# A change to a kernel

A Trainium2 kernel in Tile. Each change is traced through the code before it is run; then its result is given, and at the end why.

## The inputs

From the reference program:

~~~python
D_MODEL = 1024
BATCH = 1
SEQ = 512
DEPTH = 1
MIX_WIDTH = D_MODEL
DIFF_WIDTH = MIX_WIDTH // 2
GMLP_WIDTH = MIX_WIDTH - DIFF_WIDTH
DIFF_HEADS = 4
DIFF_HEAD_DIM = DIFF_WIDTH // (2 * DIFF_HEADS)
QK_WIDTH = DIFF_HEADS * DIFF_HEAD_DIM
GMLP_GROUPS = 8
GMLP_GROUP_DIM = GMLP_WIDTH // GMLP_GROUPS
CHUNK = 128
Q_BLOCK = 128
IN_WIDTH = 4 * QK_WIDTH + DIFF_WIDTH + 2 * GMLP_WIDTH
N_EXPERTS = 32
TOP_K = 4
D_FF = D_MODEL
SWIGLU_LIMIT = 7.0
SWIGLU_ALPHA = 1.702
EXPERT_BLOCK = 128
LN_EPS = 1e-5
DEEPNORM_ALPHA = (2.0 * DEPTH) ** 0.25
DEEPNORM_BETA = (8.0 * DEPTH) ** -0.25
kernel_name = "hybrid_diffattn_gmlp_moe_deepnorm"
_first_inputs = setup_inputs
_narrow_inputs = setup_inputs
~~~

The reference program's inputs, by name, type and shape:

~~~text
x: float32 [1, 512, 1024]
w_in: float32 [1, 1024, 2560]
lambda_q1: float32 [1, 64]
lambda_k1: float32 [1, 64]
lambda_q2: float32 [1, 64]
lambda_k2: float32 [1, 64]
subln_g: float32 [1, 128]
gmlp_ln_g: float32 [1, 512]
gmlp_ln_b: float32 [1, 512]
w_spatial: float32 [1, 8, 128, 128]
b_spatial: float32 [1, 8, 128]
w_o: float32 [1, 1024, 1024]
ln1_g: float32 [1, 1024]
ln1_b: float32 [1, 1024]
w_router: float32 [1, 1024, 32]
b_router: float32 [1, 32]
w_up: float32 [1, 32, 1024, 2048]
b_up: float32 [1, 32, 2048]
w_down: float32 [1, 32, 1024, 1024]
b_down: float32 [1, 32, 1024]
ln2_g: float32 [1, 1024]
ln2_b: float32 [1, 1024]
~~~

## The kernel

This version passes the check below. Parts that the changes do not touch are left out, as marked.

~~~python
import math
from contextlib import ExitStack
import concourse.bass as bass
from concourse import mybir
from concourse._compat import with_exitstack
from concourse.masks import make_identity
F32 = mybir.dt.float32
# ... lines 8 to 13 stand in the diff
PSUM = bass.MemoryType.PSUM
S = 512
D = 1024
NT = 4
KT = 8
NE = 32
ALPHA = 2.0 ** 0.25
EPS = 1e-5
# ... lines 22 to 27 left out
RAW_BUFS = 6
RING_N = 5
# ... lines 30 to 32 left out
RSQRT_SEED = float(0x5F3759DF - (1 << 22) + (1 << 30))
# ... lines 34 to 44 left out
        for _ in range(max(2, (len(stacked) + len(mid)) // k // 2)):
# ... lines 46 to 49 left out
def moe_layer(ctx, tc, x, w_in, lambda_q1, lambda_k1, lambda_q2, lambda_k2, subln_g, gmlp_ln_g,
# ... lines 51 to 54 left out
    psp = ctx.enter_context(tc.tile_pool(name="ps", bufs=1, space=PSUM))
    PG = psp.tile([128, 1024], F32, name="PG")
    PL = psp.tile([128, 1024], F32, name="PL")
    PD = psp.tile([128, 1024], F32, name="PD")
    X0 = psp.tile([128, 512], F32, name="X0")
    X1 = psp.tile([128, 512], F32, name="X1")
    xb = [X0, X1]
    count = {}
    def nxt(kind, n):
        count[kind] = count.get(kind, -1) + 1
        return count[kind] % n
    def xbank():
# ... lines 67 to 74 stand in the diff
            n *= v
        a = t[0:p, off:off + n]
        if len(shape) == 2:
            a = a.rearrange("p (a b) -> p a b", a=shape[0])
# ... lines 79 to 85 stand in the diff
    small = [0]
    def sm(*shape, p=128, dt=F32):
        n = 1
        for v in shape:
            n *= v
        o = small[0]
        small[0] += n
        assert small[0] <= SMALL_WORDS, small
        a = view(SM, o, *shape, p=p)
        return a if dt is F32 else a.bitcast(dt)
# ... lines 96 to 121 stand in the diff
    def load_part(g, j, parts):
        if g not in wraw:
            wraw[g] = view(raw_tile(), 0, 8, 512)
        n = 8 // parts
        nc.sync.dma_start(wraw[g][:, j * n:(j + 1) * n], win_v[:, j * n:(j + 1) * n, COL[g]:COL[g] + 512])
    def load_group(g, parts=2):
        for j in range(parts):
            load_part(g, j, parts)
    nc.sync.dma_start(xs[:, 0], x2[0:128])
    load_part("v", 0, 4)
    for i in range(1, NT):
# ... lines 133 to 140 stand in the diff
    ones = view(t_const, 128, 128)
    nc.gpsimd.memset(ones, 1.0)
    maskneg = view(t_const, 0, 128)
# ... lines 144 to 149 stand in the diff
    tri_str = view(t_const, 384, 128)
    nc.gpsimd.affine_select(out=tri_str, in_=ones, pattern=[[1, 128]], base=0,
                            channel_multiplier=-1, compare_op=OP.is_gt, fill=0.0)
    iota = words("iota", 128)
# ... lines 154 to 156 left out
    pcol = sm(1)
    nc.gpsimd.iota(pcol, pattern=[[0, 1]], base=0, channel_multiplier=1,
                   allow_small_or_imprecise_dtypes=True)
    xTh = view(BC, 0, 8, 512)
    xTl = view(BC, 4096, 8, 512)
    xs_v = xs.rearrange("p i (q k) -> p i q k", k=8)
    half_banks = [PD[:, 0:512], PD[:, 512:1024], X0, X1]
    for i in range(NT):
        ts_ = slice(i * 128, (i + 1) * 128)
        for hf in range(2):
            pt = half_banks[(2 * i + hf) % 4].rearrange("p (k t) -> p k t", k=4)
            for k in range(4):
# ... lines 169 to 186 stand in the diff
            for i in range(NT):
                ts_ = slice(i * 128, (i + 1) * 128)
                for kk in range(2):
                    kt = 2 * j + kk
                    nc.tensor.matmul(banks[i], xTh[:, kt, ts_], wh[:, kk], start=(kt == 0), stop=False)
                    nc.tensor.matmul(banks[i], xTh[:, kt, ts_], wl[:, kk], start=False, stop=False)
# ... lines 193 to 227 stand in the diff
    nc.vector.tensor_tensor(lprod[:, 1], lamv[:, 2], lamv[:, 3], op=OP.mult)
    nc.vector.tensor_reduce(lsum, lprod, axis=AX.X, op=OP.add)
    nc.scalar.activation(lsum, lsum, AF.Exp)
    nc.vector.scalar_tensor_tensor(nlam, lsum[:, 1:2], LAMBDA_INIT, lsum[:, 0:1],
# ... lines 232 to 377 stand in the diff
        if s == 0:
            return slice(FIXED_EXPERT, FIXED_EXPERT + 1)
        return bass.ds(nc.sync.value_load(eid[0:1, s:s + 1], min_val=0, max_val=NE - 1), 1)
    wu_l = w_up[0].rearrange("e (p k) f -> e p k f", p=128)
# ... lines 382 to 384 left out
    def load_up(e, part, heavy):
        raw = raw_tile()
        if heavy:
            dst = raw.rearrange("p (k g f) -> p k g f", k=8, g=2)
            for g in range(2):
                nc.sync.dma_start(dst[:, :, g], wu_h[e, :, :, g, part].rearrange("o p k f -> (o p) k f"))
        else:
            dst = raw.rearrange("p (k f) -> p k f", k=2)
            nc.sync.dma_start(dst, wu_l[e, :, part * 2:part * 2 + 2].rearrange("o p k f -> (o p) k f"))
        return raw
    def load_down(e, part, heavy):
        raw = raw_tile()
        if heavy:
            src = wd_h[e, :, :, part]
            dst = raw.rearrange("p (k f) -> p k f", k=8)
        else:
            src = wd_l[e, :, part * 4:part * 4 + 4]
# ... lines 402 to 409 stand in the diff
    st1 = sm(2, 6)
    mv1 = sm(2)
    nv1, rs1, t1 = sm(1), sm(1), sm(1)
    lg = view(t_r, 384, 2, 32)
    mx8 = sm(4, 8)
    ix8 = view(t_r, 448, 4, 8).bitcast(U32)
    nmx = sm(4)
    gs4 = sm(4)
    g4 = view(t_r, 480, 4, 4)
    idf = view(t_r, 496, 4, 4)
    t_k2 = words("k2", 1024)
# ... lines 421 to 424 left out
    G = view(t_r, 256, 4, 32)
    xrs = []
    for i in range(2):
        xrs.append(view(W, i * 1024, 1024))
# ... lines 429 to 444 stand in the diff
            nc.vector.bn_stats(st_[:, c], tv[:, c])
        nc.vector.bn_aggr(mv_, st_)
        nc.vector.tensor_scalar(nv_, mv_[:, 1:2], EPS, -0.5, op0=OP.add, op1=OP.mult)
        rsqrt(rs_, nv_, t_)
        nc.vector.scalar_tensor_tensor(t, t, mv_[:, 0:1], g, op0=OP.subtract, op1=OP.mult)
        nc.vector.scalar_tensor_tensor(t, t, rs_, b, op0=OP.mult, op1=OP.add)
    x1v = x1.rearrange("p i (q k) -> p i q k", k=8)
    def ln1_route(i, P):
        xr = xrs[i % 2]
        if i >= 2:
            nc.sync.dma_start(xr, x2[i * 128:(i + 1) * 128])
# ... lines 456 to 462 stand in the diff
                nc.tensor.transpose(tp[:, k], x1v[:, i, :, hf * 4 + k], ident)
            (nc.scalar.copy if hf == 0 else nc.vector.tensor_copy)(x1T[:, hf * 4:hf * 4 + 4], tp)
        lp = xbank()[:, 0:32]
        for k in range(KT):
            nc.tensor.matmul(lp, x1T[:, k], wr[:, k], start=(k == 0), stop=(k == 7))
        lgi = lg[:, i % 2]
        nc.vector.tensor_tensor(lgi, lp, brb, op=OP.add)
# ... lines 470 to 500 left out
    nc.vector.tensor_tensor(bmask[:, 0:3], bge[:, 0:3], bge[:, 1:4], op=OP.subtract)
    nc.vector.tensor_copy(bmask[:, 3:4], bge[:, 3:4])
    nc.vector.tensor_reduce(ecol, bge[:, 1:4], axis=AX.X, op=OP.add)
    nc.vector.scalar_tensor_tensor(ecol, ecol, -32.0, pcol, op0=OP.mult, op1=OP.add)
    for (dst, src) in ((ccol, ecol), (crow, e32)):
        nc.vector.tensor_scalar(dst, src, float(FIXED_EXPERT), 1e6, op0=OP.is_equal, op1=OP.mult)
        nc.vector.tensor_tensor(dst, dst, src, op=OP.subtract)
    cj = sm(1)
    ncj = sm(1)
    nc.vector.tensor_scalar_add(cj, pcol, float(S))
# ... lines 511 to 517 stand in the diff
        prev = P
    ln1_route(NT - 1, prev)
    for part in range(2, 4):
        raw_of[(0, "u", part)] = load_up(slot_expert(0), part, False)
    t_rt = raw_tile()
    rtn = [0]
    def rt(*shape, p=128):
        n = 1
        for v in shape:
# ... lines 527 to 534 left out
        rows = slice(b * 32, (b + 1) * 32)
# ... lines 536 to 543 left out
    def list_cols(lp, rows, dst=None):
# ... lines 545 to 590 left out
    nc.vector.tensor_reduce(rank, cmp_, axis=AX.X, op=OP.add)
# ... lines 592 to 617 left out
    tb = tokc.unsqueeze(2).to_broadcast([128, 4, 32])
# ... lines 619 to 622 left out
    nc.vector.scalar_tensor_tensor(R[:, :, :, 3], gsv, 1.0 / SWIGLU, R[:, :, :, 2].bitcast(F32),
                                   op0=OP.mult, op1=OP.subtract)
    onehot = words("p64", 32, F32R)
    nc.vector.tensor_copy(onehot, P4)
    heavy = [r for r in range(1, NE) if capacity(r) > 128]
    onehot_h = words("p64h", 2 * len(heavy), F32R).rearrange("p (g s) -> p g s", g=2)
# ... lines 629 to 635 stand in the diff
    nc.vector.tensor_scalar_add(braw[64:128], braw[64:128], 1.0)
    bup = words("bup", 1024, F32R)
    nc.scalar.copy(bup, braw)
    for b in (1, 3):
        rows = slice(b * 32, (b + 1) * 32)
        nc.vector.tensor_tensor(bup[rows], braw[rows], bup[rows].bitcast(F32), op=OP.subtract)
    oh = view(words("oh", 512, F32R), 0, 4, 128)
    t_xy = words("k2", 1024)
    ys.append(t_xy)
    def list_mask(s, blk, rows):
        for i in range(NT):
# ... lines 647 to 653 left out
    def transpose_half(dst, src, hf, rows):
        sv = src.rearrange("p (q k) -> p q k", k=8)
        tp = xbank()[:, 0:4 * rows].rearrange("p (k t) -> p k t", k=4)
# ... lines 657 to 673 left out
    class Slot:
        def __init__(self, s):
            self.s = s
            self.nblk = (capacity(s) + 127) // 128
            self.rows = capacity(s) // self.nblk
            self.stacked = self.rows <= 64
            self.down_psum = PD
            assert not self.stacked or self.rows == 64
            self.lists, self.xg, self.xT, self.aT, self.y = [], [], [], [], []
        def mask(self, b):
            list_mask(self.s, b, self.rows)
        def fetch(self, b):
            idx, gt, _ = list_rows(self.s, self.rows)
# ... lines 687 to 692 left out
        def t_a(self, b, hf):
            if hf == 0:
                self.aT.append(t_buf(self.rows))
            transpose_half(self.aT[b], act2[b][0:self.rows], hf, self.rows)
        def bias(self, P, gl, c0, start=True):
            ks = slice(gl * 64, gl * 64 + 64)
            nc.tensor.matmul(P, onehot[ks, self.s:self.s + 1].to_broadcast([64, self.rows]), bup[ks, c0:c0 + 512],
                             start=start, stop=False)
        def bias_h(self, P, gl, q):
            v = onehot_h[:, gl, self.s - heavy[0]:self.s - heavy[0] + 1].to_broadcast([128, self.rows])
            nc.tensor.matmul(P[:, gl * 256:gl * 256 + 256], v, bup[:, q * 256:q * 256 + 256], start=False, stop=False)
        def stacked_mm(self, P, T, k, hi, lo, first, last):
            both = T[:, k]
            for c in range(2):
# ... lines 707 to 721 stand in the diff
            def mm(*hl):
                for n, P in enumerate(Ps):
                    for c in range(2):
                        cs = slice(c * 512, (c + 1) * 512)
                        nc.tensor.matmul(P[0:64, cs], low_ident[64:128], hl[n][64:128, cs], start=False, stop=True)
            return copies, mm
        def act(self, q):
            if self.nblk == 1:
                r_ = slice(0, self.rows)
                return act2[0][r_], PG[r_], PL[r_]
            P = (PG, PL)[q % 2].rearrange("p (b n) -> p b n", b=2)
# ... lines 733 to 740 left out
        def out_a(self, hf):
# ... lines 742 to 744 left out
            else:
                if hf == 0:
                    self.y = [y_buf(), y_buf()]
                P = (PD, PL)[hf].rearrange("p (b n) -> p b n", b=2)
                for b in range(2):
                    nc.scalar.activation(self.y[b][:, hf * 512:hf * 512 + 512], P[:, b], AF.Copy,
                                         scale=self.lists[b][1])
# ... lines 752 to 754 left out
        def up_chunks(self):
            out_ = []
            if self.stacked:
                for kt in range(KT):
                    for gl in range(2):
                        def mm(hi, lo, kt=kt, gl=gl):
                            P = (PG, PL)[gl]
# ... lines 762 to 765 left out
                        def src(t, kt=kt, gl=gl):
# ... lines 767 to 769 left out
            elif self.nblk == 1:
                for kt in range(KT):
                    for gl in range(2):
                        P = (PG, PL)[gl][0:self.rows]
# ... lines 774 to 867 left out
    for hf in range(2):
# ... lines 869 to 872 left out
        P = (PD, PG, PL, PD)[i]
# ... lines 874 to 893 left out
    for (_, c0), (r1, c1) in zip(CAP_STEPS, CAP_STEPS[1:]):
# ... lines 895 to 899 left out
    nc.vector.tensor_reduce(nbc, gts, axis=AX.X, op=OP.add)
# ... lines 901 to 932 left out
    L = RING_N
# ... lines 934 to 936 left out
    def at(c, f, lead=L):
# ... lines 938 to 946 left out
        last = {}
# ... lines 948 to 963 left out
    for n, sl in enumerate(slots):
        nb = sl.nblk
        c0 = where[(n - 2, "u", 8 if nb == 1 else 2)] if n >= 2 else 0
# ... lines 967 to 987 left out
        for hf in range(nb):
# ... lines 989 to 994 left out
    def emit_splits(c, upto):
        while emitted[0] < min(upto, len(stream)):
            key, (part, src, shape, _), last = stream[emitted[0]]
            if key is None:
                if part > c:
                    return
                ready[emitted[0]] = src()
            else:
                ready[emitted[0]] = split_ring(src(raw_of[key + (part,)]), *shape)
            emitted[0] += 1
            if last:
# ... lines 1006 to 1011 stand in the diff
            emit_splits(c, c + 1)
            stream[c][1][3](*ready.pop(c))
            emit_splits(c + 1, limit(c + 1))
            for _, f in events.pop(c, []):
                f()
        for c in sorted(events):
            for _, f in events[c]:
                f()
    itm = sm(9)
# ... lines 1021 to 1029 left out
    with tc.For_i(0, trips, 1) as it:
# ... lines 1031 to 1053 left out
        def transposed(dst, src):
            sv = src.rearrange("p (q k) -> p q k", k=8)
            for hf in range(2):
                tp = xb[hf].rearrange("p (k t) -> p k t", k=4)
# ... lines 1058 to 1061 left out
        for c in range(4):
            P = (PG, PL)[c // 2][:, (c % 2) * 512:(c % 2) * 512 + 512]
# ... lines 1064 to 1070 left out
        nc.scalar.activation(sg, g, AF.Sigmoid, scale=SWIGLU)
# ... lines 1072 to 1080 left out
        nc.scalar.activation(y, PD, AF.Copy, scale=gt)
# ... lines 1082 to 1096 left out
def kernel(**inputs):
# ... lines 1098 to 1104 left out
    for name in _INS:
        a = _np.ascontiguousarray(inputs[name])
        arrays[f"in_{name}_dram"] = a
        args.append(nc.dram_tensor(f"in_{name}_dram", a.shape, _mybir.dt.from_np(a.dtype), kind="ExternalInput").ap())
    for i, (shape, dtype) in enumerate(_OUTS):
        dt = _mybir.dt.from_np(_np.dtype(dtype))
        args.append(nc.dram_tensor(f"out_{i}_dram", shape, dt, kind="ExternalOutput").ap())
# ... lines 1112 to 1116 left out
~~~

## The check

Each version is built for the chip and then run in the instruction-level simulator with its race detector on. The run must end, and the outputs must be finite and agree with the reference within bounds. A version can fail by a data race, a semaphore race, a deadlock, NaN or inf, wrong values, a read of memory that it has not written, or a refusal by the build. The simulator fills memory that was never written with NaN and refuses most reads of bytes that still belong to an earlier tile. Tile gives a tile its slot at its first write; tiles of one tag take their slots in the order in which the code first writes them, while other ready work may be reordered; a deadlock over slots is found when the kernel is built.

## Change 1, to the kernel above

~~~diff
--- before.py
+++ after.py
@@ -8,6 +8,7 @@
 F32R = mybir.dt.float32r
 I32 = mybir.dt.int32
 U32 = mybir.dt.uint32
+BF16 = mybir.dt.bfloat16
 AF = mybir.ActivationFunctionType
 OP = mybir.AluOpType
 AX = mybir.AxisListType
@@ -67,8 +68,9 @@
         return xb[nxt("x", 2)]
     def words(tag, n, dt=F32, bufs=1):
         return pool.tile([128, n], dt, tag=tag, bufs=bufs, name=f"{tag}_{nxt('tile', 1 << 30)}")
-    def raw_tile(dt=F32):
-        return words("raw", 4096, dt, bufs=RAW_BUFS)
+    def raw_tile(dt=F32, at=None):
+        j = nxt("raw", RAW_BUFS) if at is None else at
+        return words(f"raw{j}", 4096, dt)
     def view(t, off, *shape, p=128):
         n = 1
         for v in shape:
@@ -79,7 +81,7 @@
         elif len(shape) == 3:
             a = a.rearrange("p (a b c) -> p a b c", a=shape[0], b=shape[1])
         return a
-    ring = words("ring", RING_N * 2048, F32R)
+    ring = [words(f"ring{j}", 2048, F32R) for j in range(RING_N)]
     BC = words("bc", 8192, F32R)
     W = words("w", 6144)
     SM = words("small", SMALL_WORDS)
@@ -96,26 +98,36 @@
     def split_to(hi, lo, src, eng=nc.vector):
         nc.scalar.copy(hi, src)
         eng.tensor_tensor(lo, src, hi.bitcast(F32), op=OP.subtract)
+    ring_n = [3]
+    def ring_next():
+        return ring[nxt("ring", ring_n[0])]
+    def ring_new(j, dt=F32R):
+        ring[j] = words(f"ring{j}", 2048, dt)
+        return ring[j]
     def split_ring(src, *shape, eng=nc.vector):
-        o = nxt("ring", RING_N) * 2048
-        hi = view(ring, o, *shape)
-        lo = view(ring, o + 1024, *shape)
+        e = ring_next()
+        hi = view(e, 0, *shape)
+        lo = view(e, 1024, *shape)
         split_to(hi, lo, src, eng)
         return hi, lo
-    def rsqrt(y, nvh, t):
+    def rsqrt_steps(y, nvh, t):
         one = nvh.shape[-1] == 1
-        nc.vector.tensor_single_scalar(t.bitcast(I32), nvh.bitcast(I32), 1, op=OP.logical_shift_right)
-        nc.vector.tensor_scalar(y.bitcast(I32), t.bitcast(I32), -1.0, RSQRT_SEED, op0=OP.mult, op1=OP.add)
+        steps = [lambda: nc.vector.tensor_single_scalar(t.bitcast(I32), nvh.bitcast(I32), 1, op=OP.logical_shift_right),
+                 lambda: nc.vector.tensor_scalar(y.bitcast(I32), t.bitcast(I32), -1.0, RSQRT_SEED, op0=OP.mult,
+                                                 op1=OP.add)]
         for _ in range(3):
             if one:
-                nc.vector.scalar_tensor_tensor(t, y, nvh, y, op0=OP.mult, op1=OP.mult)
+                steps.append(lambda: nc.vector.scalar_tensor_tensor(t, y, nvh, y, op0=OP.mult, op1=OP.mult))
             else:
-                nc.vector.tensor_tensor(t, y, y, op=OP.mult)
-                nc.vector.tensor_tensor(t, t, nvh, op=OP.mult)
-            nc.vector.scalar_tensor_tensor(y, t, 1.5, y, op0=OP.add, op1=OP.mult)
+                steps.append(lambda: nc.vector.tensor_tensor(t, y, y, op=OP.mult))
+                steps.append(lambda: nc.vector.tensor_tensor(t, t, nvh, op=OP.mult))
+            steps.append(lambda: nc.vector.scalar_tensor_tensor(y, t, 1.5, y, op0=OP.add, op1=OP.mult))
+        return steps
+    def rsqrt(y, nvh, t):
+        for f in rsqrt_steps(y, nvh, t):
+            f()
     x2 = x[0]
     xs = view(raw_tile(), 0, 4, 1024)
-    t_hh = raw_tile()
     win_v = w_in[0].rearrange("(p k) f -> p k f", p=128)
     COL = {"q": 0, "k": 512, "v": 1024, "gu": 1536, "gv": 2048}
     wraw = {}
@@ -133,8 +145,27 @@
         nc.sync.dma_start(xs[:, i], x2[i * 128:(i + 1) * 128])
     for j in range(1, 4):
         load_part("v", j, 4)
+    load_group("gv")
+    gln = view(words("k2", 1024), 0, 2, 512)
+    nc.sync.dma_start(gln[:, 0], gmlp_ln_g.partition_broadcast(128))
+    nc.sync.dma_start(gln[:, 1], gmlp_ln_b.partition_broadcast(128))
+    t_lam = words("bup", 1024)
+    lamv = view(t_lam, 0, 4, 64)
+    for n, v in enumerate((lambda_q1, lambda_k1, lambda_q2, lambda_k2)):
+        nc.sync.dma_start(lamv[:, n], v.partition_broadcast(128))
+    gcol = sm(1)
+    nc.sync.dma_start(gcol, subln_g.rearrange("o e -> e o"))
+    bsp = sm(8)
+    nc.sync.dma_start(bsp, b_spatial[0].rearrange("g t -> t g"))
+    wsraw = view(W, 2048, 8, 128)
+    nc.sync.dma_start(wsraw, w_spatial[0].rearrange("g t s -> t g s"))
     load_group("q")
     load_group("k")
+    t_r = words("r", 512)
+    wr = view(t_r, 0, 8, 32)
+    nc.sync.dma_start(wr, w_router[0].rearrange("(p k) e -> p k e", p=128))
+    brb = sm(32)
+    nc.sync.dma_start(brb, b_router.partition_broadcast(128))
     ident = words("ident", 128)
     make_identity(nc, ident)
     t_const = words("oh", 512)
@@ -144,6 +175,10 @@
     nc.gpsimd.memset(maskneg, 0.0)
     nc.gpsimd.affine_select(out=maskneg, in_=maskneg, pattern=[[-1, 128]], base=0,
                             channel_multiplier=1, compare_op=OP.is_ge, fill=-1e30)
+    ident_b = words("lowid", 128, BF16)
+    nc.gpsimd.tensor_copy(ident_b, ident)
+    mask_b = words("zeros", 128, BF16)
+    nc.gpsimd.tensor_copy(mask_b, maskneg)
     tri_inc = view(t_const, 256, 128)
     nc.gpsimd.affine_select(out=tri_inc, in_=ones, pattern=[[1, 128]], base=0,
                             channel_multiplier=-1, compare_op=OP.is_ge, fill=0.0)
@@ -169,18 +204,16 @@
                 nc.tensor.transpose(pt[:, k], xs_v[:, i, :, hf * 4 + k], ident)
             ks = slice(hf * 4, hf * 4 + 4)
             split_to(xTh[:, ks, ts_], xTl[:, ks, ts_], pt)
-    def proj_T(g, banks):
-        for j in range(4):
-            wh, wl = split_ring(wraw[g][:, 2 * j:2 * j + 2], 2, 512)
-            for kk in range(2):
-                kt = 2 * j + kk
-                for c in range(4):
-                    cs = slice(c * 128, (c + 1) * 128)
-                    nc.tensor.matmul(banks[c], wh[:, kk, cs], xTh[:, kt], start=(kt == 0), stop=False)
-                    nc.tensor.matmul(banks[c], wh[:, kk, cs], xTl[:, kt], start=False, stop=False)
-                for c in range(4):
-                    cs = slice(c * 128, (c + 1) * 128)
-                    nc.tensor.matmul(banks[c], wl[:, kk, cs], xTh[:, kt], start=False, stop=(kt == 7))
+    def proj_T(g, c0, banks, j):
+        wv = wraw[g].rearrange("p k (c h f) -> p k h c f", c=2, h=2)
+        wh, wl = split_ring(wv[:, 2 * j:2 * j + 2, c0], 2, 2, 128)
+        for kk in range(2):
+            kt = 2 * j + kk
+            for c in range(2):
+                nc.tensor.matmul(banks[c], wh[:, kk, c], xTh[:, kt], start=(kt == 0), stop=False)
+                nc.tensor.matmul(banks[c], wh[:, kk, c], xTl[:, kt], start=False, stop=False)
+            for c in range(2):
+                nc.tensor.matmul(banks[c], wl[:, kk, c], xTh[:, kt], start=False, stop=(kt == 7))
     def proj_N(g, banks):
         for j in range(4):
             wh, wl = split_ring(wraw[g][:, 2 * j:2 * j + 2], 2, 512)
@@ -193,35 +226,11 @@
                     nc.tensor.matmul(banks[i], xTl[:, kt, ts_], wh[:, kk], start=False, stop=(kt == 7))
     gl_banks = [PG[:, 0:512], PG[:, 512:1024], PL[:, 0:512], PL[:, 512:1024]]
     proj_N("v", gl_banks)
-    t_v = raw_tile(F32R)
+    t_v = raw_tile(F32R, 5)
     vh, vl = view(t_v, 0, 4, 512), view(t_v, 2048, 4, 512)
     for i in range(NT):
         split_to(vh[:, i], vl[:, i], gl_banks[i])
-    proj_T("q", half_banks)
-    t_q = raw_tile(F32R)
-    qTh, qTl = view(t_q, 0, 4, 512), view(t_q, 2048, 4, 512)
-    for c in range(4):
-        split_to(qTh[:, c], qTl[:, c], half_banks[c])
-    lamv = view(t_hh, 0, 4, 64)
-    for n, v in enumerate((lambda_q1, lambda_k1, lambda_q2, lambda_k2)):
-        nc.sync.dma_start(lamv[:, n], v.partition_broadcast(128))
-    wsraw = view(t_hh, 256, 8, 128)
-    nc.sync.dma_start(wsraw, w_spatial[0].rearrange("g t s -> t g s"))
-    gcol = sm(1)
-    nc.sync.dma_start(gcol, subln_g.rearrange("o e -> e o"))
-    bsp = sm(8)
-    nc.sync.dma_start(bsp, b_spatial[0].rearrange("g t -> t g"))
-    t_r = words("r", 512)
-    wr = view(t_r, 0, 8, 32)
-    nc.sync.dma_start(wr, w_router[0].rearrange("(p k) e -> p k e", p=128))
-    brb = sm(32)
-    nc.sync.dma_start(brb, b_router.partition_broadcast(128))
-    proj_T("k", gl_banks)
-    t_k = raw_tile(F32R)
-    kTh, kTl = view(t_k, 0, 4, 512), view(t_k, 2048, 4, 512)
-    for c in range(4):
-        split_to(kTh[:, c], kTl[:, c], gl_banks[c])
-    lprod = view(t_hh, 2304, 2, 64)
+    lprod = view(t_lam, 256, 2, 64)
     lsum = sm(2)
     nlam = sm(1)
     nc.vector.tensor_tensor(lprod[:, 0], lamv[:, 0], lamv[:, 1], op=OP.mult)
@@ -232,146 +241,326 @@
                                    op0=OP.subtract, op1=OP.subtract)
     gcol8 = sm(1)
     nc.vector.tensor_scalar_mul(gcol8, gcol, 1.0 - LAMBDA_INIT)
-    t_ws = raw_tile(F32R)
-    wsTh = view(t_ws, 0, 8, 128)
-    wsTl = view(t_ws, 1024, 8, 128)
-    wsm = view(t_hh, 1280, 8, 128)
+    proj_N("gv", half_banks)
+    wsTh = view(ring[3], 0, 8, 128)
+    wsTl = view(ring[3], 1024, 8, 128)
+    wsm = view(W, 3072, 8, 128)
     for half in range(2):
-        pt = xbank().rearrange("p (g t) -> p g t", g=4)
+        pt = (PL[:, 0:512], PL[:, 512:1024])[half].rearrange("p (g t) -> p g t", g=4)
         for g in range(4):
             nc.tensor.transpose(pt[:, g], wsraw[:, half * 4 + g], ident)
         nc.vector.tensor_tensor(wsm[:, half * 4:half * 4 + 4], pt,
                                 tri_inc.unsqueeze(1).to_broadcast([128, 4, 128]), op=OP.mult)
     split_to(wsTh, wsTl, wsm)
-    t_a = raw_tile(F32R)
-    aTh, aTl = view(t_a, 0, 4, 512), view(t_a, 2048, 4, 512)
-    load_group("gv")
-    load_group("gu")
-    oT = view(W, 4096, 4, 512)
-    mx = sm(4, 2)
-    ssum = sm(4, 2)
-    rs = sm(4, 2)
-    def scores(h):
-        for i in range(NT):
-            n = (i + 1) * 128
-            rows = slice((h % 2) * 64, (h % 2) * 64 + 64)
-            sc = PD.rearrange("p (b n) -> p b n", b=2)
-            qs = slice(i * 128, (i + 1) * 128)
-            for b in range(2):
-                c = 2 * b + h // 2
-                nc.tensor.matmul(sc[:, b, 0:n], qTh[rows, c, qs], kTh[rows, c, 0:n], start=True, stop=False)
-                nc.tensor.matmul(sc[:, b, 0:n], qTh[rows, c, qs], kTl[rows, c, 0:n], start=False, stop=False)
-                nc.tensor.matmul(sc[:, b, 0:n], qTl[rows, c, qs], kTh[rows, c, 0:n], start=False, stop=True)
-            nc.vector.tensor_tensor(sc[:, :, n - 128:n], sc[:, :, n - 128:n],
-                                    maskneg.unsqueeze(1).to_broadcast([128, 2, 128]), op=OP.add)
-            u = nxt("softmax", 4)
-            nc.vector.tensor_reduce(mx[:, u], sc[:, :, 0:n], axis=AX.X, op=OP.max)
-            nc.vector.tensor_scalar_mul(mx[:, u], mx[:, u], -0.125)
-            p = view(W, (u % 2) * 1024, 2, 512)
-            for b in range(2):
-                nc.scalar.activation(p[:, b, 0:n], sc[:, b, 0:n], AF.Exp, bias=mx[:, u, b:b + 1],
-                                     scale=0.125, accum_out=ssum[:, u, b:b + 1])
-            nc.vector.reciprocal(rs[:, u], ssum[:, u])
-            nc.vector.tensor_tensor(rs[:, u, 1:2], rs[:, u, 1:2], nlam, op=OP.mult)
-            nc.vector.tensor_scalar_mul(p[:, 0, 0:n], p[:, 0, 0:n], rs[:, u, 0:1])
-            nc.vector.scalar_tensor_tensor(p[:, 0, 0:n], p[:, 1, 0:n], rs[:, u, 1:2], p[:, 0, 0:n],
-                                           op0=OP.mult, op1=OP.add)
-            tp = xbank().rearrange("p (j t) -> p j t", j=4)
-            for j in range(i + 1):
-                nc.tensor.transpose(tp[:, j], p[:, 0, j * 128:(j + 1) * 128], ident)
-            split_to(aTh[:, 0:i + 1, qs], aTl[:, 0:i + 1, qs], tp[:, 0:i + 1])
-    def av(h):
-        o = xbank()
-        es = slice(h * 128, (h + 1) * 128)
-        for j in range(NT):
-            q = slice(j * 128, 512)
-            nc.tensor.matmul(o[:, q], vh[:, j, es], aTh[:, j, q], start=(j == 0), stop=False)
-            nc.tensor.matmul(o[:, q], vh[:, j, es], aTl[:, j, q], start=False, stop=False)
-            nc.tensor.matmul(o[:, q], vl[:, j, es], aTh[:, j, q], start=False, stop=(j == 3))
-        nc.scalar.copy(oT[:, h], o)
-    for h in range(4):
-        scores(h)
-        av(h)
-    zero = words("k2", 1024)
+    gvb = view(W, 2048, 4, 512)
+    t_vn = raw_tile(F32R, 1)
+    vnh, vnl = view(t_vn, 0, 4, 512), view(t_vn, 2048, 4, 512)
+    st = sm(4, 6)
+    mv = sm(4, 2)
+    nv4, rstd, t4 = sm(4), sm(4), sm(4)
+    for i in range(NT):
+        nc.scalar.activation(gvb[:, i], half_banks[i], AF.Gelu)
+        nc.vector.bn_stats(st[:, i], gvb[:, i])
+        nc.vector.bn_aggr(mv[:, i], st[:, i])
+    nc.vector.tensor_scalar(nv4, mv[:, :, 1], EPS, -0.5, op0=OP.add, op1=OP.mult)
+    rsqrt(rstd, nv4, t4)
+    for i in range(NT):
+        nc.vector.scalar_tensor_tensor(gvb[:, i], gvb[:, i], mv[:, i, 0:1], gln[:, 0], op0=OP.subtract, op1=OP.mult)
+        nc.vector.scalar_tensor_tensor(gvb[:, i], gvb[:, i], rstd[:, i:i + 1], gln[:, 1], op0=OP.mult, op1=OP.add)
+        split_to(vnh[:, i], vnl[:, i], gvb[:, i])
+    t_q = raw_tile(F32R, 0)
+    t_k = raw_tile(F32R, 2)
+    qTh, qTl = view(t_q, 0, 4, 512), view(t_q, 2048, 4, 512)
+    kTh, kTl = view(t_k, 0, 4, 512), view(t_k, 2048, 4, 512)
+    def proj_qk(g, c0, P, parts=range(4)):
+        th, tl = (qTh, qTl) if g == "q" else (kTh, kTl)
+        banks = [P[:, 0:512], P[:, 512:1024]]
+        for j in parts:
+            proj_T(g, c0, banks, j)
+            if j == 3:
+                for n in range(2):
+                    split_to(th[:, c0 + 2 * n], tl[:, c0 + 2 * n], banks[n])
+    proj_qk("q", 0, PG)
+    zb = gvb
+    for gg in range(2):
+        zt = [PL[:, 0:256], X0[:, 0:256], PL[:, 512:768], X1[:, 0:256]]
+        for g4 in range(4):
+            g = gg * 4 + g4
+            gs = slice(g * 64, (g + 1) * 64)
+            nc.tensor.matmul(zt[g4], wsTh[:, g], vnh[:, :, gs], start=True, stop=False)
+            nc.tensor.matmul(zt[g4], wsTh[:, g], vnl[:, :, gs], start=False, stop=False)
+            nc.tensor.matmul(zt[g4], wsTl[:, g], vnh[:, :, gs], start=False, stop=True)
+            nc.scalar.activation(zb[:, :, gs], zt[g4].rearrange("p (c d) -> p c d", c=4),
+                                 AF.Identity, bias=bsp[:, g:g + 1])
+    zero = words("bup", 1024)
     nc.gpsimd.memset(zero, 0.0)
     x1d = tc.dram_tile([S + 128, D], F32, name="x1d")
     accd = tc.dram_tile([S + 128, D], F32, name="accd")
     nc.sync.dma_start(x1d[S:S + 128], zero)
     nc.sync.dma_start(accd[S:S + 128], zero)
-    gln = view(words("bup", 1024), 0, 2, 512)
-    nc.sync.dma_start(gln[:, 0], gmlp_ln_g.partition_broadcast(128))
-    nc.sync.dma_start(gln[:, 1], gmlp_ln_b.partition_broadcast(128))
-    proj_N("gv", gl_banks)
-    gvb = view(W, 2048, 4, 512)
-    t_vn = raw_tile(F32R)
-    vnh, vnl = view(t_vn, 0, 4, 512), view(t_vn, 2048, 4, 512)
-    st = sm(4, 6)
-    mv = sm(4, 2)
-    nv4, rstd, t4 = sm(4), sm(4), sm(4)
-    for i in range(NT):
-        nc.scalar.activation(gvb[:, i], gl_banks[i], AF.Gelu)
-        nc.vector.bn_stats(st[:, i], gvb[:, i])
-        nc.vector.bn_aggr(mv[:, i], st[:, i])
-    nc.vector.tensor_scalar(nv4, mv[:, :, 1], EPS, -0.5, op0=OP.add, op1=OP.mult)
-    rsqrt(rstd, nv4, t4)
-    for i in range(NT):
-        nc.vector.tensor_scalar(gvb[:, i], gvb[:, i], mv[:, i, 0:1], rstd[:, i:i + 1],
-                                op0=OP.subtract, op1=OP.mult)
-        nc.vector.tensor_tensor(gvb[:, i], gvb[:, i], gln[:, 0], op=OP.mult)
-        nc.gpsimd.tensor_tensor(gvb[:, i], gvb[:, i], gln[:, 1], op=OP.add)
-        split_to(vnh[:, i], vnl[:, i], gvb[:, i])
-    zb = gvb
-    for gg in range(2):
-        zt = PD.rearrange("p (g n) -> p g n", g=4)
-        for g4 in range(4):
-            g = gg * 4 + g4
-            gs = slice(g * 64, (g + 1) * 64)
-            nc.tensor.matmul(zt[:, g4], wsTh[:, g], vnh[:, :, gs], start=True, stop=False)
-            nc.tensor.matmul(zt[:, g4], wsTh[:, g], vnl[:, :, gs], start=False, stop=False)
-            nc.tensor.matmul(zt[:, g4], wsTl[:, g], vnh[:, :, gs], start=False, stop=True)
-            nc.scalar.activation(zb[:, :, gs], zt[:, g4].rearrange("p (c d) -> p c d", c=4),
-                                 AF.Identity, bias=bsp[:, g:g + 1])
-    proj_N("gu", gl_banks)
+    wraw["gu"] = view(raw_tile(at=1), 0, 8, 512)
+    load_group("gu")
+    wo_v = w_o[0].rearrange("(k p) f -> p k f", p=128)
+    woraw, woh, wol = [None, None], [None, None], [None, None]
+    def load_wo(hf, at):
+        woraw[hf] = view(raw_tile(at=at), 0, 4, 1024)
+        nc.sync.dma_start(woraw[hf], wo_v[:, hf * 4:hf * 4 + 4])
+    proj_qk("k", 0, PD)
+    oT = view(W, 4096, 4, 512)
+    mx = sm(4, 2)
+    ssum = sm(16, 2)
+    rs = sm(4, 1)
     mixh = view(BC, 0, 8, 512)
     mixl = view(BC, 4096, 8, 512)
-    sq = view(W, 0, 4, 512)
-    sel = sm(4, 4)
-    nc.gpsimd.memset(sel, 0.0)
-    for h in range(4):
-        nc.gpsimd.memset(sel[:, h, h:h + 1], 1.0)
-    for h in range(4):
-        nc.scalar.activation(sq[:, h], oT[:, h], AF.Square)
-    mp = xbank()
-    for h in range(4):
-        nc.tensor.matmul(mp[0:4], sel[:, h], sq[:, h], start=(h == 0), stop=(h == 3))
-    t_ub = raw_tile()
-    msv = view(t_ub, 2048, 3, 512, p=4)
-    nc.vector.tensor_scalar(msv[:, 0], mp[0:4], -0.5 / 128.0, -0.5 * EPS, op0=OP.mult, op1=OP.add)
-    rsqrt(msv[:, 1], msv[:, 0], msv[:, 2])
-    for h in range(4):
-        rp_ = xbank()
-        nc.tensor.matmul(rp_, ident[0:4, h:h + 1].to_broadcast([4, 128]), msv[:, 1], start=True, stop=True)
-        nc.vector.scalar_tensor_tensor(oT[:, h], oT[:, h], gcol8, rp_, op0=OP.mult, op1=OP.mult)
-        split_to(mixh[:, h], mixl[:, h], oT[:, h])
-    woraw = [view(raw_tile(), 0, 4, 1024) for _ in range(2)]
-    wo_v = w_o[0].rearrange("(k p) f -> p k f", p=128)
-    for hf in range(2):
-        nc.sync.dma_start(woraw[hf], wo_v[:, hf * 4:hf * 4 + 4])
-    ub = view(t_ub, 0, 4, 512)
-    for i in range(NT):
-        nc.scalar.activation(ub[:, i], gl_banks[i], AF.Gelu)
-        nc.vector.tensor_tensor(ub[:, i], ub[:, i], zb[:, i], op=OP.mult)
-        tp = xbank().rearrange("p (k t) -> p k t", k=4)
+    t_p = words("bup", 1024)
+    pbuf = [view(W, 0, 2, 512), view(W, 1024, 2, 512), view(t_p, 0, 2, 512)]
+    class Attend:
+        def __init__(self, u):
+            self.u, self.h, self.i = u, u // NT, u % NT
+            self.n = (self.i + 1) * 128
+            self.qs = slice(self.i * 128, self.n)
+            self.sc = (PG, PD)[u % 2].rearrange("p (b n) -> p b n", b=2)
+            self.p = pbuf[u % 3]
+            self.aT = view(ring[4], (u % 2) * 1024, 2, 4, 128)
+        def s_mm(self):
+            h, n, sc, qs = self.h, self.n, self.sc, self.qs
+            rows = slice((h % 2) * 64, (h % 2) * 64 + 64)
+            for b in range(2):
+                c = 2 * b + h // 2
+                nc.tensor.matmul(sc[:, b, 0:n], qTh[rows, c, qs], kTh[rows, c, 0:n], start=True, stop=False)
+                nc.tensor.matmul(sc[:, b, 0:n], qTh[rows, c, qs], kTl[rows, c, 0:n], start=False, stop=False)
+                nc.tensor.matmul(sc[:, b, 0:n], qTl[rows, c, qs], kTh[rows, c, 0:n], start=False, stop=False)
+                nc.tensor.matmul(sc[:, b, n - 128:n], ident_b, mask_b, start=False, stop=True)
+        def s_max(self):
+            u, n, sc = self.u, self.n, self.sc
+            nc.vector.tensor_reduce(mx[:, u % 4], sc[:, :, 0:n], axis=AX.X, op=OP.max)
+            nc.vector.tensor_scalar_mul(mx[:, u % 4], mx[:, u % 4], -0.125)
+        def s_exp(self):
+            u, n, sc, p = self.u, self.n, self.sc, self.p
+            for b in range(2):
+                nc.scalar.activation(p[:, b, 0:n], sc[:, b, 0:n], AF.Exp, bias=mx[:, u % 4, b:b + 1],
+                                     scale=0.125, accum_out=ssum[:, u, b:b + 1])
+        def s_mix(self):
+            u, n, p = self.u, self.n, self.p
+            r = rs[:, u % 4]
+            nc.vector.reciprocal(r, ssum[:, u, 1:2])
+            nc.vector.scalar_tensor_tensor(r, ssum[:, u, 0:1], nlam, r, op0=OP.mult, op1=OP.mult)
+            nc.vector.scalar_tensor_tensor(p[:, 0, 0:n], p[:, 1, 0:n], r, p[:, 0, 0:n], op0=OP.mult, op1=OP.add)
+        def t_mm(self):
+            self.tp = X0.rearrange("p (j t) -> p j t", j=4)[:, 0:self.i + 1]
+            for j in range(self.i + 1):
+                nc.tensor.transpose(self.tp[:, j], self.p[:, 0, j * 128:(j + 1) * 128], ident)
+        def t_split(self):
+            split_to(self.aT[:, 0, 0:self.i + 1], self.aT[:, 1, 0:self.i + 1], self.tp)
+        def v_mm(self):
+            h, i, aT, o = self.h, self.i, self.aT, X1[:, 0:128]
+            es = slice(h * 128, (h + 1) * 128)
+            for j in range(i + 1):
+                nc.tensor.matmul(o, vh[:, j, es], aT[:, 0, j], start=(j == 0), stop=False)
+                nc.tensor.matmul(o, vh[:, j, es], aT[:, 1, j], start=False, stop=False)
+                nc.tensor.matmul(o, vl[:, j, es], aT[:, 0, j], start=False, stop=(j == i))
+        def v_out(self):
+            nc.scalar.copy(oT[:, self.h, self.qs], X1[:, 0:128])
+    msv = sm(3, 4)
+    t_n = words("k2", 1024)
+    later = []
+    def split_later(hi, lo, src):
+        nc.scalar.copy(hi, src)
+        later.append(lambda: nc.vector.tensor_tensor(lo, src, hi.bitcast(F32), op=OP.subtract))
+    def flush():
+        while later:
+            later.pop(0)()
+    def rms_square(h):
+        nc.scalar.activation(view(t_n, 0, 512), oT[:, h], AF.Square)
+    drops = []
+    def drip(n):
+        for _ in range(min(n, len(drops))):
+            drops.pop(0)()
+    def rms_sums(h):
+        sq = view(t_n, 0, 512)
+        for i in range(NT):
+            nc.tensor.matmul(X1[:, 128 + i:129 + i], sq[:, i * 128:(i + 1) * 128], ones[:, 0:1], start=True, stop=True)
+        s0 = ssum[:, 4 * h:4 * h + 4, 0]
+        y, v, t = msv[:, 1], msv[:, 0], msv[:, 2]
+        nc.vector.scalar_tensor_tensor(y, s0, -0.5 * EPS, s0, op0=OP.mult, op1=OP.mult)
+        nc.vector.scalar_tensor_tensor(v, X1[:, 128:132], -0.5 / 128.0, y, op0=OP.mult, op1=OP.add)
+        drops.extend(rsqrt_steps(y, v, t))
+    def rms_rows(h):
+        for i in range(NT):
+            nc.tensor.matmul(X0[:, i * 128:(i + 1) * 128], msv[:, 1, i:i + 1].to_broadcast([128, 128]), ident,
+                             start=True, stop=True)
+        nc.vector.scalar_tensor_tensor(oT[:, h], oT[:, h], gcol8, X0, op0=OP.mult, op1=OP.mult)
+    def mix_attn(h, split=split_later):
+        split(mixh[:, h], mixl[:, h], oT[:, h])
+    gu_s = view(ring_new(3, F32), 0, 4, 512)
+    def gate(i):
+        nc.vector.tensor_tensor(gu_s[:, i], gu_s[:, i], zb[:, i], op=OP.mult)
+    def mix_gated(i):
+        tp = xb[i % 2].rearrange("p (k t) -> p k t", k=4)
         for k in range(4):
-            nc.tensor.transpose(tp[:, k], ub[:, i, k * 128:(k + 1) * 128], ident)
+            nc.tensor.transpose(tp[:, k], gu_s[:, i, k * 128:(k + 1) * 128], ident)
         ts_ = slice(i * 128, (i + 1) * 128)
         split_to(mixh[:, 4:8, ts_], mixl[:, 4:8, ts_], tp)
-    woh, wol = [], []
-    for hf in range(2):
-        woh.append(view(raw_tile(F32R), 0, 4, 1024))
-        wol.append(view(raw_tile(F32R), 0, 4, 1024))
-        for k in range(4):
-            split_to(woh[hf][:, k], wol[hf][:, k], woraw[hf][:, k])
+    def wo_part(i, kt, first, last):
+        P = (PL, PG, PD, PL)[i]
+        ts_ = slice(i * 128, (i + 1) * 128)
+        for n, (m, w) in enumerate(((mixh, woh), (mixh, wol), (mixl, woh))):
+            for c in range(2):
+                cs = slice(c * 512, (c + 1) * 512)
+                nc.tensor.matmul(P[:, cs], m[:, kt, ts_], w[kt // 4][:, kt % 4, cs],
+                                 start=(first and n == 0), stop=(last and n == 2))
+        return P
+    def alloc_wo(hf, jh, jl):
+        woh[hf], wol[hf] = (view(raw_tile(F32R, j), 0, 4, 1024) for j in (jh, jl))
+    def split_wo(hf, k, split=split_later):
+        split(woh[hf][:, k], wol[hf][:, k], woraw[hf][:, k])
+    att = [Attend(u) for u in range(16)]
+    qk = [("q", j) for j in range(4)] + [("k", j) for j in range(4)]
+    qkw = [None] * 8
+    def qk_split(f, split=split_later):
+        g, j = qk[f]
+        wv = wraw[g].rearrange("p k (c h f) -> p k h c f", c=2, h=2)
+        e = ring_next()
+        qkw[f] = view(e, 0, 2, 2, 128), view(e, 1024, 2, 2, 128)
+        split(*qkw[f], wv[:, 2 * j:2 * j + 2, 1])
+    def qk_mm(f, kk):
+        banks = [PL[:, 0:512], PL[:, 512:1024]]
+        wh, wl = qkw[f]
+        kt = 2 * qk[f][1] + kk
+        for c in range(2):
+            nc.tensor.matmul(banks[c], wh[:, kk, c], xTh[:, kt], start=(kt == 0), stop=False)
+            nc.tensor.matmul(banks[c], wh[:, kk, c], xTl[:, kt], start=False, stop=False)
+        for c in range(2):
+            nc.tensor.matmul(banks[c], wl[:, kk, c], xTh[:, kt], start=False, stop=(kt == 7))
+    def qk_out(g):
+        th, tl = (qTh, qTl) if g == "q" else (kTh, kTl)
+        for n in range(2):
+            split_later(th[:, 1 + 2 * n], tl[:, 1 + 2 * n], PL[:, 512 * n:512 * n + 512])
+        flush()
+    guw = {}
+    def gu_split(f, split=split_later):
+        j = f % 4
+        e = ring_next()
+        guw[f] = view(e, 0, 2, 512), view(e, 1024, 2, 512)
+        split(*guw[f], wraw["gu"][:, 2 * j:2 * j + 2])
+    def gu_mm(f, kk):
+        wh, wl = guw[f]
+        kt = 2 * (f % 4) + kk
+        for n in range(2):
+            i = 2 * (f // 4) + n
+            ts_ = slice(i * 128, (i + 1) * 128)
+            P = PL[:, n * 512:n * 512 + 512]
+            nc.tensor.matmul(P, xTh[:, kt, ts_], wh[:, kk], start=(kt == 0), stop=False)
+            nc.tensor.matmul(P, xTh[:, kt, ts_], wl[:, kk], start=False, stop=False)
+            nc.tensor.matmul(P, xTl[:, kt, ts_], wh[:, kk], start=False, stop=(kt == 7))
+    def gu_out(half):
+        nc.scalar.copy(gu_s[:, 2 * half:2 * half + 2], PL.rearrange("p (i f) -> p i f", i=2))
+    GU_SPLIT = [4, 5, 6, 7, 9, 10, 11, 12]
+    def fill(k):
+        f = k + 2
+        if f < 8:
+            if f < 6:
+                qk_split(f + 2)
+            qk_mm(f, 0)
+            qk_mm(f, 1)
+            if f % 4 == 3:
+                qk_out(qk[f][0])
+            if f == 4:
+                load_wo(0, 3)
+        if 6 <= k < 15:
+            g0, g1 = (max(0, 2 * k - 13), min(8, 2 * k - 11)) if k < 11 else (2 * k - 14, 2 * k - 12)
+            for g in range(g0, g1):
+                gu_mm(g // 2, g % 2)
+        if k in GU_SPLIT:
+            gu_split(GU_SPLIT.index(k))
+        if k in (10, 14):
+            gu_out((k - 10) // 4)
+        if k >= 5 and k % 4 == 1:
+            rms_sums(k // 4 - 1)
+        if k == 13:
+            alloc_wo(0, 4, 1)
+        if k in (13, 14, 15):
+            split_wo(0, k - 13)
+        if k >= 4 and k % 4 == 0:
+            rms_square(k // 4 - 1)
+        if k in (7, 11):
+            drip(99)
+            rms_rows(k // 4 - 1)
+        if k == 13:
+            load_wo(1, 0)
+        if k == 14:
+            mix_attn(0)
+            mix_attn(1)
+    with tc.manual_schedule():
+        qk_split(0)
+        qk_split(1)
+        flush()
+        for k in range(-2, 16):
+            late = k == 6
+            if k < 14 and not late:
+                att[k + 2].s_mm()
+                att[k + 2].s_max()
+            drip(2)
+            if k >= 0:
+                att[k].t_mm()
+                att[k].t_split()
+            drip(2)
+            if k >= 1:
+                att[k - 1].v_mm()
+                att[k - 1].v_out()
+            if k < 14 and not late:
+                att[k + 2].s_exp()
+            if -1 <= k < 15:
+                att[k + 1].s_mix()
+            flush()
+            drip(2)
+            if late:
+                att[k + 2].s_mm()
+                att[k + 2].s_max()
+                att[k + 2].s_exp()
+            fill(k)
+        for kt in range(2):
+            wo_part(0, kt, kt == 0, False)
+        drip(99)
+        att[15].v_mm()
+        att[15].v_out()
+        rms_rows(2)
+        rms_square(3)
+        for kt in range(2):
+            wo_part(1, kt, kt == 0, False)
+        mix_attn(2, split_to)
+        rms_sums(3)
+        drip(99)
+        for i in range(2):
+            nc.scalar.activation(gu_s[:, 2 * i:2 * i + 2], gu_s[:, 2 * i:2 * i + 2], AF.Gelu)
+        for kt in range(2):
+            wo_part(2, kt, kt == 0, False)
+        gate(0)
+        wo_part(0, 2, False, False)
+        rms_rows(3)
+        mix_attn(3, split_to)
+        split_wo(0, 3, split_to)
+        alloc_wo(1, 2, 3)
+        mix_gated(0)
+        wo_part(1, 2, False, False)
+        gate(1)
+        mix_gated(1)
+        split_wo(1, 0, split_to)
+        wo_part(2, 2, False, False)
+        wo_part(0, 3, False, False)
+        split_wo(1, 1, split_to)
+        gate(2)
+        mix_gated(2)
+        split_wo(1, 2, split_to)
+        wo_part(1, 3, False, False)
+        split_wo(1, 3, split_to)
+        gate(3)
+        mix_gated(3)
+        wo_part(2, 3, False, False)
+    def wo_rest(i):
+        for kt in range(4 if i < 3 else 0, KT):
+            P = wo_part(i, kt, kt == 0, kt == 7)
+        return P
     raw_of = {}
     eid = sm(32, p=1, dt=I32)
     def slot_expert(s):
@@ -402,8 +591,8 @@
             dst = raw.rearrange("p (k f) -> p k f", k=4)
         nc.sync.dma_start(dst, src.rearrange("o p k f -> (o p) k f"))
         return raw
-    t_b = raw_tile()
-    ln1 = view(t_b, 0, 2, 1024)
+    ln1 = view(ring_new(0, F32), 0, 2, 1024)
+    t_xT = ring_new(1, F32)
     nc.sync.dma_start(ln1[:, 0], ln1_g.partition_broadcast(128))
     nc.sync.dma_start(ln1[:, 1], ln1_b.partition_broadcast(128))
     x1 = view(W, 2048, 4, 1024)
@@ -429,16 +618,6 @@
         nc.sync.dma_start(xrs[i], x2[i * 128:(i + 1) * 128])
     for part in range(2):
         raw_of[(0, "u", part)] = load_up(slot_expert(0), part, False)
-    def wo_tile(i):
-        P = (PG, PL, PD, PG)[i]
-        ts_ = slice(i * 128, (i + 1) * 128)
-        for kt in range(KT):
-            for n, (m, w) in enumerate(((mixh, woh), (mixh, wol), (mixl, woh))):
-                for c in range(2):
-                    cs = slice(c * 512, (c + 1) * 512)
-                    nc.tensor.matmul(P[:, cs], m[:, kt, ts_], w[kt // 4][:, kt % 4, cs],
-                                     start=(kt == 0 and n == 0), stop=(kt == 7 and n == 2))
-        return P
     def layer_norm_rows(t, st_, mv_, nv_, rs_, t_, g, b):
         tv = t.rearrange("p (c n) -> p c n", c=2)
         for c in range(2):
@@ -456,7 +635,7 @@
         nc.vector.scalar_tensor_tensor(x1[:, i], xr, ALPHA, P, op0=OP.mult, op1=OP.add)
         layer_norm_rows(x1[:, i], st1, mv1, nv1, rs1, t1, ln1[:, 0], ln1[:, 1])
         nc.sync.dma_start(x1d[i * 128:(i + 1) * 128], x1[:, i])
-        x1T = view(t_b, 2048 + (i % 2) * 1024, 8, 128)
+        x1T = view(t_xT, (i % 2) * 1024, 8, 128)
         for hf in range(2):
             tp = xbank().rearrange("p (k t) -> p k t", k=4)
             for k in range(4):
@@ -511,7 +690,7 @@
     nc.vector.tensor_scalar_mul(ncj, cj, -1.0)
     prev = None
     for i in range(NT):
-        P = wo_tile(i)
+        P = wo_rest(i)
         if prev is not None:
             ln1_route(i - 1, prev)
             gates(i - 1)
@@ -629,7 +808,7 @@
     nc.vector.tensor_scalar(onehot_h[:, 1], P4[:, heavy[0]:heavy[-1] + 1], bge[:, 2:3], None, op0=OP.mult)
     nc.vector.tensor_tensor(onehot_h[:, 0], P4[:, heavy[0]:heavy[-1] + 1], onehot_h[:, 1].bitcast(F32),
                             op=OP.subtract)
-    zeros = words("zeros", 64, mybir.dt.bfloat16)
+    zeros = words("zeros", 128, BF16)
     nc.vector.memset(zeros, 0.0)
     low_ident = words("lowid", 64, F32R)
     nc.vector.tensor_copy(low_ident, ident[:, 64:128])
@@ -707,15 +886,14 @@
                 cs = slice(c * 512, (c + 1) * 512)
                 nc.tensor.matmul(P[:, cs], both, hi[:, cs], start=first, stop=False)
                 if last:
-                    nc.tensor.matmul(P[64:128, cs], zeros, zeros[:, 0:1].to_broadcast([128, 512]),
+                    nc.tensor.matmul(P[64:128, cs], zeros[:, 0:64], zeros[:, 0:1].to_broadcast([128, 512]),
                                      start=False, stop=True)
             for c in range(2):
                 cs = slice(c * 512, (c + 1) * 512)
                 nc.tensor.matmul(P[0:64, cs], both[:, 0:64], lo[:, cs], start=False, stop=False)
         def fold(self, Ps):
             def copies():
-                o = nxt("ring", RING_N) * 2048
-                hl = view(ring, o, 2, 1024)
+                hl = view(ring_next(), 0, 2, 1024)
                 for n, P in enumerate(Ps):
                     nc.scalar.copy(hl[64:128, n], P[64:128])
                 return hl[:, 0], hl[:, 1]
@@ -1006,6 +1184,10 @@
                 issue_load()
     def limit(c):
         return min([c + L] + [q + 1 + lead for q in range(c - 1, c + L) for lead, _ in events.get(q, [])])
+    ring_n[0] = RING_N
+    count["ring"] = -1
+    for j in (0, 1, 3):
+        ring_new(j)
     with tc.manual_schedule():
         emit_splits(0, limit(0))
         for c in range(len(stream)):
~~~

### Trace

1. Hunks in order.
 - BF16 is added.
 - `raw_tile` now takes one-slot tags raw0..raw5, by count or by `at`.
 - `ring` becomes five tiles ring0..ring4, with `ring_n` at 3 and `ring_new`.
 - `rsqrt` becomes a list of steps; `t_hh` goes.
 - The loads of gv, gln, lambda, gcol, bsp, wsraw and router move earlier.
 - `ident_b` and `mask_b` take tags lowid and zeros.
 - `proj_T` does half the columns per call.
 - The gv part of gMLP moves ahead of attention.
 - Attention becomes a software pipeline under `tc.manual_schedule()`, with `split_later`/`flush`, `fill(k)`, the rms pieces and `wo_part` in PL, PG, PD.
 - `ln1` and `x1T` move to ring0 and ring1; `wo_tile` becomes `wo_rest`.
 - `zeros` widens; `fold` uses `ring_next`; ring0, 1 and 3 are renewed before the expert stream.

2. Raw slots, run by hand. xs is raw0, v raw1, gv raw2, q raw3, k raw4, so the count stands at 4. `raw_tile(F32R, 5)` takes raw5 for `t_v`. `t_vn` takes raw1 after `proj_N("v")` has read the v weights. `t_q` takes raw0 after the transposes of xs, and `t_k` takes raw2 after `proj_N("gv")`. gu takes raw1 after the `zt` matmuls have read vnh and vnl. Each new first write follows the last read of the old tile in code order.

3. Raw slots inside the pipeline. `load_wo(0, 3)` comes at f == 4, so k = 2. The q splits are indices 0..3; index 3 is issued at f = 1, k = -1, and its deferred half is flushed at k = 0. `load_wo(1, 0)` comes at k = 13, after `att[15].s_mm()` in the same trip has read qTh. `alloc_wo(0, 4, 1)` at k = 13 puts hi in raw4 and lo in raw1. The last `gu_split` is at k = 12 and its deferred half is flushed at k = 13 before `fill(13)`. No slot cycle appears here.

4. Ring entries. Is an entry overwritten while still needed? `gu_split` 0, 1, 2 run at k = 4, 5, 6. `gu_mm` covers g = 0 at k = 6 and g = 1, 2 at k = 7, then split 3 reuses the entry of split 0, whose two halves are both consumed by `gu_mm(0, 0)` and `gu_mm(0, 1)`. At k = 10 g runs 7..7, completing half 0, and `gu_out(0)` follows. At k = 11 g is 8, 9; at k = 14 it is 14, 15, then `gu_out(1)`. Three entries suffice.

5. Mask matmul. `nc.tensor.matmul(sc[:, b, n - 128:n], ident_b, mask_b, start=False, stop=True)` adds identity times mask onto written columns. Both operands are bf16 in SBUF and the output is fp32 in PSUM, in the bank opened by the first `start=True`. By the Trainium skill's PSUM page, `last_mm` has no observable effect, so the earlier columns that end with `stop=False` hold their sums on the chip.

6. BC is shared by xTh and mixh. `mix_attn(0)` and `mix_attn(1)` run at k = 14 at the end of `fill`, after `gu_mm(7, 1)`, the last reader of xTh and xTl. Their deferred low halves run at the flush of k = 15. That order holds.

7. RMS steps. `rms_square` is at k = 4, 8, 12 for h = 0, 1, 2, after `v_out` of u = 3, 7, 11 in the same trip. The sums are at 5, 9, 13. `drip(99)` empties the steps before `rms_rows` at 7 and 11, and again after the loop before `rms_rows(2)`. Head 3 is done after `att[15].v_out()`. All are written before being read.

8. Who runs the deferred halves of the w_o splits? `split_later` does `nc.scalar.copy(hi, src)` at once and appends the subtraction that writes `lo`. Only `flush()` runs it. Calls to `flush()` stand in `qk_out` (k = 1 and 5), before the loop, and once per trip, ahead of `fill(k)`.
 - k = 13: `fill` calls `split_wo(0, 0)`; its lo is flushed at k = 14.
 - k = 14: `split_wo(0, 1)` and two `mix_attn`; flushed at k = 15.
 - k = 15: `split_wo(0, 2)` appends one closure after that trip's flush. `range(-2, 16)` ends here.

9. Does anything run that last closure? The lines after the loop are printed in full: `wo_part`, `drip(99)`, `v_mm`, `rms_rows`, `mix_attn(2, split_to)` and so on. `drip` pops `drops`, not `later`. The later splits pass `split_to`, which does not touch `later`. `flush` is a name new in this diff and no printed line after the loop calls it, while the left-out lines predate it. The write to `wol[0][:, 2]` is never issued.

10. Who reads those bytes? `wo_part(0, 2, False, False)` takes `w[kt // 4][:, kt % 4, cs]` with kt = 2 and w = `wol` at n = 1. That is `wol[0][:, 2]`, words 2048..3071 of raw1. `wo_part(1, 2)`, `wo_part(2, 2)` and `wo_rest(3)` read it too. The tile in raw1 got its slot when lo of k = 0 was written; words 2048..3071 were last written for the gu weights, an earlier tile. Words 3072..4095 are written by `split_wo(0, 3, split_to)`, so only quarter 2 is missing. The omission does not depend on the schedule.

11. Remaining places. ln1 in ring0 and `t_xT` in ring1 are written after the last qk and gu uses. Parts 0 and 1 of expert slot 0 land in raw5 and raw0, after `v_mm` and `split_wo(1, 3)`. `sm` grows by 24 + 12 - 4 - 16 = 16 words; `SMALL_WORDS` is in lines left out, so its assert cannot be judged here. lowid and zeros are 256 bytes each.

12. Weighing. The certain fault is the closure left in `later` after trip 15: the low part of w_o block 2 is read without having been written, in bytes still belonging to the gu tile. No earlier certain fault was found; the unseen `SMALL_WORDS` leaves a small chance of a build refusal. The forecast is a refused read of stale or unwritten memory at `wo_part(0, 2, ...)`.

Verdict before the run: it reads memory that it has not written, or goes out of bounds (chance of passing: 4 in 100).

### Result

The version read memory that it had not written, or went out of bounds.

~~~text
RuntimeError: Attempt to read data for sbuf tensor raw1_32_1302 (id: 38) accessed memory that's potentially conflicting with
  - raw1_26_553 (line 70, id: 32)
~~~

## Trying a fix

Steps 8 to 10 found it. The message's `raw1_32_1302` is the tile that `alloc_wo(0, 4, 1)` put in raw1 for `wol[0]`, and `raw1_26_553` is the gu tile that held raw1 before. Line 70 is the `pool.tile` line in `words`. The subtraction deferred at k = 15 needs a `flush()` after the loop.

~~~diff
--- before.py
+++ after.py
@@ -520,4 +520,5 @@
                 att[k + 2].s_exp()
             fill(k)
+        flush()
         for kt in range(2):
             wo_part(0, kt, kt == 0, False)
~~~

After the loop `later` holds one closure, so the new `flush()` writes `wol[0][:, 2]` before `wo_part(0, 2, False, False)` reads it. Its source in raw3 is not replaced until `split_wo(1, 0, split_to)`, so no slot order turns round, and no memory is added. The refused read stopped the run before the routing and expert stages, where renewed rings or an unseen line could hide a second fault. None shows in the printed lines. Chance of passing: 84 in 100.

The patched version passed the check.

The pass confirms that no other fault stood between this version and the check; the patched version was not run on a chip. The patch cures the fault: the closure that `split_wo(0, 2)` queued is now issued before any `wo_part` call. It gives up no part of the change, and the printed code shows no other entry left in `later` or `drops` after its last use.

## Why change 1 failed

The rule that reading bytes of an earlier tile is refused comes from the check and the message. The earlier kernel was safe here because `split_to` issued both halves of each w_o split at once. By the code, a chip would multiply stale gu weights as the low part of w_o and get wrong sums; not run.

The trace in hindsight. The forecast was right, and steps 8 to 10 decided it. Recounted against the code, steps 8, 9 and 10 hold. Step 11 left open `SMALL_WORDS`, whose value is not printed; the simulator was reached, so the assert did not refuse the build.

To carry over. When a software pipeline defers writes to a queue emptied at a fixed point in each trip, check what the last trip appends after that point, and that something issues those writes before the first read of what they write.
